# A change to a kernel

A Trainium2 kernel in raw Bass. Each change is traced through the code before it is run; then its result is given, and at the end why.

## The inputs

From the reference program:

~~~python
D_MODEL = 1024
BATCH = 1
SEQ = 256
DEPTH = 2
HEAD_DIM = 64
N_MOBA_HEADS = D_MODEL // (2 * HEAD_DIM)
N_DSA_HEADS = D_MODEL // (2 * HEAD_DIM)
MOBA_WIDTH = N_MOBA_HEADS * HEAD_DIM
DSA_WIDTH = N_DSA_HEADS * HEAD_DIM
MIX_WIDTH = MOBA_WIDTH + DSA_WIDTH
ROPE_THETA = 500000.0
ROPE_DIM = HEAD_DIM // 4
MOBA_BLOCK = 256
MOBA_TOPK = 3
MOBA_Q_CHUNK = 32
N_IDX_HEADS = 8
IDX_DIM = 64
DSA_TOPK = 256
DSA_Q_CHUNK = 64
D_FF = 2816
CONV_WIDTH = 3
NORM_EPS = 1e-6
N_MOD = 6
PROJ_WIDTH = 3 * MOBA_WIDTH + 3 * DSA_WIDTH + N_IDX_HEADS * IDX_DIM + IDX_DIM + N_IDX_HEADS
D_MIX = D_MODEL
S5_WIDTH = D_MIX // 2
S5_GROUP_CH = 16
S5_GROUPS = S5_WIDTH // S5_GROUP_CH
S5_STATE = 64
S5_CHUNK = 128
GLA_WIDTH = D_MIX - S5_WIDTH
GLA_HEADS = 4
GLA_DK = GLA_WIDTH // 2
GLA_HEAD_K = GLA_DK // GLA_HEADS
GLA_HEAD_V = GLA_WIDTH // GLA_HEADS
GLA_GATE_RANK = 16
GLA_GATE_TAU = 16.0
GLA_CHUNK = 64
IN_COLS = S5_WIDTH + 2 * GLA_DK + 2 * GLA_WIDTH + GLA_GATE_RANK
N_EXPERTS = 8
def setup_inputs(seed=0):
    out = dict(first_inputs(seed))
    for name, value in second_inputs(seed + 1).items():
        if name != "x":
            out[name + "_2"] = value
    return out
def setup_inputs(seed=0):
    import zlib
    import numpy as np
    out = dict(_drawn_inputs(seed))
    spreads = {}
    factors = {'g_post_mix': 3.225,
     'g_pre_ffn': 2.961,
     'b_conv': 3.409,
     'g_post_ffn': 4.053,
     'mod_b_2': 3.206,
     's5_lam_re_2': 64.0,
     's5_lam_im_2': 33.832,
     's5_log_dt_2': 35.912,
     's5_b_re_2': 35.408,
     's5_b_im_2': 54.616,
     's5_c_re_2': 43.696,
     's5_c_im_2': 38.544,
     's5_b_glu_2': 64.0,
     'gla_b_alpha_2': 8.0,
     'gla_head_gain_2': 5.808,
     'ln_mix_b_2': 2.721,
     'moe_b_router_2': 5.621,
     'ln_ffn_b_2': 2.839}
    for name, (base, spread) in spreads.items():
        noise = np.random.default_rng([zlib.crc32(name.encode()), seed]).standard_normal(out[name].shape)
        drawn = base * np.exp(spread * noise) if base else spread * noise
        out[name] = jnp.asarray(drawn.astype(out[name].dtype))
    for name, factor in factors.items():
        out[name] = (out[name] * factor).astype(out[name].dtype)
    return out
~~~

## The kernel

This version passes the check below. Parts that the changes do not touch are left out, as marked.

~~~python
import math
import numpy as np
import concourse.bass as bass
from concourse import mybir
F32 = mybir.dt.float32
F32R = mybir.dt.float32r
U8 = mybir.dt.uint8
ALU = mybir.AluOpType
ACT = mybir.ActivationFunctionType
AX = mybir.AxisListType
P = 128
D = 1024
S = 256
NT = S // P
KD = D // P
# ... lines 16 to 23 left out
FF = (2816, 2816, 3584, 3584)
NE = 8
# ... lines 26 to 31 left out
SLOTS = 7
REGION = 20224
SLOT = KD * CW
# ... lines 35 to 50 left out
MW = 2 * CW
GROUPS = FF[3] // MW
CAP = P
OVER = 32
EXTRA = 2 * S // (CAP + 1)
TURNS = NE + EXTRA
assert S <= 2 * CAP
TURN = []
# ... lines 59 to 63 left out
STEP = {what: j for j, what in enumerate(TURN)}
TURNED = {STEP["gate", 1, 1]: 0, STEP["down", GROUPS - 2, 0]: GROUPS - 1} | {STEP["down", g - 1, 1]: g for g in range(1, GROUPS - 1)}
# ... lines 66 to 71 stand in the diff
assert CHUNKS % SLOTS == 0
def by_pool(j):
# ... lines 74 to 116 left out
        self.count, self.at, self.owner = {}, {}, {}
    def of(self, engine):
        return Done(self, engine)
    def until(self, *event):
        return self.sems[event[0]], self.known[event]
    def within(self, r, back, *event):
        name = event[0]
        each = self.known["each", name]
        return self.sems[name], r * each + max(self.known[event] - back * each, 0)
class Done:
    def __init__(self, signals, engine):
        self.signals, self.engine, self.last = signals, engine, None
    def begin(self):
        self.before = dict(self.signals.count)
    def end(self, *names):
        for n in names:
            self.signals.at["each", n] = self.signals.count[n] - self.before.get(n, 0)
# ... lines 134 to 137 left out
        s.at[event] = s.count[name]
# ... lines 139 to 144 left out
        assert event not in s.at, event
        s.count[name] = s.count.get(name, 0) + 16
        s.at[event] = s.count[name]
# ... lines 148 to 155 left out
    kind, l, _, g = key[:4]
    if kind == "down":
        return ("pe_used", "down", l, 0, g)
    return ("pe_tile", "up", l, 0, 2 * g + 1) if key[4] else ("pe_used", "up", l, g)
# ... lines 160 to 211 left out
def program(nc, A, out, sems, known):
    sig = Signals(sems, known)
    until, within = sig.until, sig.within
    sb = lambda name, cols, dt=F32: nc.alloc_sbuf_tensor(name, [P, cols], dt)[:, :]
    parts = {}
    def sb_split(name, cols):
        t = sb(name, cols)
        parts[name] = nc.alloc_sbuf_tensor_at(name + "_part", [P, cols], F32R, offset=nc.sbuf_base - 4 * cols)
        return t
    def split(ap):
        return bass.AP(parts[ap.tensor.name], ap.offset, ap.ap)
    def whole(ap):
        return split(ap).bitcast(F32)
    plan = chunk_plan()
    where = {key: i for i, (key, _) in enumerate(plan)}
    x = sb("x", NT * D).rearrange("p (t d) -> p t d", t=NT)
# ... lines 228 to 234 stand in the diff
    mod_acc = sb("mod_acc", CW)
# ... lines 236 to 242 stand in the diff
    ident = sb("ident_sb", P)
    causal = sb("causal_sb", NT * S).rearrange("p (t s) -> p t s", t=NT)
# ... lines 245 to 248 left out
    before = sb("before_sb", NE * NE).rearrange("p (a b) -> p a b", a=NE)
# ... lines 250 to 262 left out
    moe = sb("moe", 12 * NE * NT).rearrange("p (v t e) -> p v t e", v=12, t=NT)
# ... lines 264 to 266 left out
        def __init__(self, at=0):
# ... lines 268 to 343 left out
    earlier = cm("", n=P)
    iota = cm("", n=CAP)
    xg = cm("", k=KD, n=CAP)
    xg_hi = cm("", k=KD, n=CAP)
    pick = cm("", t=NT, n=CAP)
# ... lines 349 to 352 left out
    moe_hT_hi = cm("", b=2, n=MW)
    moe_y = cm("", n=D)
    over_pick = cm("", t=NT, n=P)
    over_spread = cm("", n=S)
    over_s = cm("", n=P)
    moe_hi = [cm("", n=SLOT) for _ in range(SLOTS - 1)] + [hT.rearrange("p k s -> p (k s)")]
    place = cm("", t=NT, n=TURNS)
# ... lines 360 to 365 left out
    over_y_lo = moe_s
# ... lines 367 to 372 stand in the diff
    junk = ffn_tmp.rearrange("p b s -> p (b s)")
    level_rows = idx_r.rearrange("p b s -> p (b s)")
    psum = [nc.alloc_psum_tensor(f"bank{i}", [P, 512], F32)[:, :] for i in range(8)]
    bank_of = {}
# ... lines 377 to 429 left out
        _, k, n = source(key)
        return slot(key)[:, 0:k * n].rearrange("p (k n) -> p k n", k=k)
    def hi_part(key):
        _, k, n = source(key)
# ... lines 434 to 440 left out
        _, k, n = source(key)
# ... lines 442 to 454 left out
    with nc.Block() as block:
        @block.tensor
        def _(pe):
# ... lines 458 to 461 left out
            def bank(key, freed, among=None):
                among = among or usable[0]
                b = among[turn[0] % len(among)]
                turn[0] += 1
                if user[b]:
                    pe.wait_ge(*until(*user[b]))
                user[b] = freed
                bank_of[key] = b
                return psum[b]
            def transposes(key, freed, pieces, among=None):
                o = bank(key, freed, among)
                for c, piece in pieces:
                    m = nc.tensor.transpose(o[0:piece.shape[1], c:c + P], piece, ident)
                m.then_inc(*done("pe_tile", *key))
# ... lines 476 to 494 left out
                m.then_inc(*done("pe_tile", "columns", l, part))
# ... lines 496 to 500 left out
                m.then_inc(*done("pe_tile", "gate", l, h))
# ... lines 502 to 521 left out
                            m.then_inc(*done("pe_tile", "norm", l, stage, b))
# ... lines 523 to 539 left out
                        m.then_inc(*done("pe_tile", "norm_t", l, t, b))
# ... lines 541 to 552 left out
                        m.then_inc(*done("pe_tile", *key))
# ... lines 554 to 571 left out
                m.then_inc(*done("pe_tile", *key))
# ... lines 573 to 584 left out
                m.then_inc(*done("pe_tile", *key))
# ... lines 586 to 600 left out
                    m.then_inc(*done("pe_tile", *key))
# ... lines 602 to 623 left out
                            m.then_inc(*done("pe_tile", "idx", l, t, n))
# ... lines 625 to 650 left out
                                    m.then_inc(*done("pe_tile", "sc", l, w))
# ... lines 652 to 681 left out
                        m.then_inc(*done("pe_tile", "pv", l, u - 2))
# ... lines 683 to 736 left out
                        m.then_inc(*done("pe_tile", "y", l, "mix"))
# ... lines 738 to 759 left out
                                last.then_inc(*done("pe_tile", "up", l, 0, 2 * g + i))
# ... lines 761 to 788 left out
                                last.then_inc(*(done("pe_tile", "y", l, "ffn") if t else done("pe_used", "y", l, "ffn")))
# ... lines 790 to 817 left out
                norm_tiles(l, "mix", b_turned)
# ... lines 819 to 831 left out
                    m.then_inc(*done("pe_tile", "lg", l))
# ... lines 833 to 841 left out
                                    m.then_inc(*done("pe_tile", "bu", l, u, r))
# ... lines 843 to 864 left out
                                    m.then_inc(*done("pe_tile", "s5o", l, u))
# ... lines 866 to 905 left out
                    m.then_inc(*done("pe_tile", "glu", l, b))
# ... lines 907 to 916 left out
                        m.then_inc(*done("pe_tile", *key))
# ... lines 918 to 934 left out
                            m.then_inc(*done("pe_tile", "off", l, par))
# ... lines 936 to 948 left out
                                    m.then_inc(*done("pe_tile", "lv", l, n, par))
# ... lines 950 to 961 left out
                    m.then_inc(*done("pe_tile", "go", l, t))
# ... lines 963 to 973 left out
            def route():
# ... lines 975 to 978 left out
                for b in range(4):
                    pe.wait_ge(*until("hTd" if b % 2 else "hT", 3, "ffn", b))
# ... lines 981 to 985 left out
                    if b == 1:
                        for t in range(NT):
                            nc.tensor.matmul(halves[0][0:NE, t * P:(t + 1) * P], router_b[0:1, :], ones[0:1, :],
# ... lines 989 to 994 stand in the diff
                for t in range(NT):
                    m = nc.tensor.matmul(logits[:, t * 4 * NE:(t + 1) * 4 * NE].rearrange("p (g c) -> p g c", g=4),
                                         router_out[:, t * P:(t + 1) * P], pieces, start=True, stop=True)
# ... lines 998 to 1014 stand in the diff
                        last = nc.tensor.matmul(z_b, split(spread[:, t * P:(t + 1) * P]), split(y[:, c * 512:(c + 1) * 512]),
                                                start=y is moe_y, stop=y is moe_y_lo)
                    last.then_inc(*done(*event))
                def over_products(j, n, late=False):
# ... lines 1019 to 1021 left out
                    if not late:
                        pe.wait_ge(*loaded(("moe", 3, "wide", j), n, 1))
# ... lines 1024 to 1036 left out
                    else:
                        at = (what == "up") * P
                        for right in rights:
                            for i in range(KD // 2):
                                k = a * (KD // 2) + i
                                for q in range(4):
                                    last = nc.tensor.matmul(psum[2 + g % 2][OVER * q:OVER * (q + 1), at:at + P], over_x[:, k, :],
                                                            right[:, i, q * P:(q + 1) * P], start=k == 0 and right is rights[0],
                                                            stop=k == KD - 1 and right is rights[-1], skip_group_check=True)
# ... lines 1046 to 1051 stand in the diff
                            nc.tensor.matmul(z_b[:, k * OVER:(k + 1) * OVER], x[:, t, k * P:(k + 1) * P], over_pick[:, t, 0:OVER],
                                             start=t == 0, stop=t == NT - 1)
                    for t in range(NT):
                        m = nc.tensor.transpose(z_b[:, S + t * P:S + (t + 1) * P], over_pick[:, t, :], ident)
                    m.then_inc(*done("pe_tile", "over_picked"))
                def body(e, r):
                    now, before_ = turn_waits(e, r)
# ... lines 1059 to 1064 stand in the diff
                                pe.wait_ge(*now("moe_h", g - (1 if wide else 2)))
                            elif before_:
                                pe.wait_ge(*before_("moe_h", GROUPS - 1 - g))
                        if what == "down" and a == 0:
                            pe.wait_ge(*now("moe_hT_lo", g))
                            if g == 0 and before_:
                                pe.wait_ge(*now("moe_y_lo", 1))
                        pe.wait_ge(*now("moe_lo_pool" if by_pool(j) else "moe_lo", j))
                        wh, w = moe_parts(e, j)
                        if what == "down":
                            for i in range(2):
                                hs = slice((2 * a + i) * P, (2 * a + i + 1) * P)
                                for c in range(2):
                                    cs = slice(c * 512, (c + 1) * 512)
# ... lines 1079 to 1091 left out
                            over_products(j + 2, r).then_inc(*done("pe_tile", "over", j + 2))
                            over_products(j + 3, r).then_inc(*done("pe_tile", "over", j + 3))
# ... lines 1094 to 1096 left out
                            nc.tensor.transpose(psum[2 + f % 2][:, 0:P], over_h, ident).then_inc(*done("pe_tile", "over_turned", f))
# ... lines 1098 to 1105 left out
                        if j + wide in Z_AT and before_:
                            i = Z_AT[j + wide]
                            if i == 0:
                                pe.wait_ge(*until("dve_chain", "over_x"))
                                pe.wait_ge(*until("act_chain", "over_spread"))
                            pe.wait_ge(*(now("moe_added", i - 1) if i else now("moe_y_lo", 1)))
                            spread_y(i, "moe_z", i, e)
                        if j == (0 if wide else SPREAD_AT):
                            if e == "loop":
                                pe.wait_ge(*now("moe_added", 3))
                            for t in range(NT):
                                m = nc.tensor.transpose((turn_b if wide else z_b)[:, t * P:(t + 1) * P], pick[:, t, :], ident)
# ... lines 1118 to 1128 stand in the diff
                    nc.tensor.matmul(o[:, part * NE:(part + 1) * NE], ones, sel[:, 0, :], start=True, stop=False)
                    m = nc.tensor.matmul(o[:, part * NE:(part + 1) * NE], lhs, sel[:, 1, :], start=False, stop=True)
                m.then_inc(*done("pe_tile", "places"))
                pe.wait_ge(*until("placed"))
# ... lines 1133 to 1142 left out
                over_products(CHUNKS - 1, n, True).then_inc(*done("pe_tile", "over_done"))
# ... lines 1144 to 1150 left out
                rows_ = (slice(0, 64), slice(64, P))
# ... lines 1152 to 1162 left out
                             start=True, stop=True).then_inc(*done("pe_tile", "cT"))
# ... lines 1164 to 1172 left out
            norm_tiles(0, "mix")
# ... lines 1174 to 1208 left out
                norm_tiles(l, "ffn")
# ... lines 1210 to 1247 left out
        def _(pool):
# ... lines 1249 to 1253 left out
                nc.gpsimd.tensor_copy(eC[:, :, 0:1], s5p[:, l - 2, 1, :].unsqueeze(2)).then_inc(*done("pool_chain", l, "c0"))
                nc.gpsimd.tensor_copy(eS[:, :, 0:1], s5p[:, l - 2, 2, :].unsqueeze(2)).then_inc(*done("pool_chain", l, "s0"))
# ... lines 1256 to 1263 left out
                nc.gpsimd.tensor_tensor(oc, ca, cb, ALU.mult).then_inc(*done("pool_chain", l, k, h0, 0))
                nc.gpsimd.tensor_tensor(ta, sa, sb_, ALU.mult).then_inc(*done("pool_chain", l, k, h0, 1))
                nc.gpsimd.tensor_tensor(os_, sa, cb, ALU.mult).then_inc(*done("pool_chain", l, k, h0, 2))
                nc.gpsimd.tensor_tensor(tb, ca, sb_, ALU.mult).then_inc(*done("pool_chain", l, k, h0, 3))
                pool.wait_ge(*done.prev())
                nc.gpsimd.tensor_tensor(oc, oc, ta, ALU.subtract).then_inc(*done("pool_chain", l, k, h0, 4))
                nc.gpsimd.tensor_tensor(os_, os_, tb, ALU.add).then_inc(*done("pool_chain", l, k, h0, 5))
# ... lines 1271 to 1290 left out
            def mixture():
                def body(e, r):
                    now, _ = turn_waits(e, r)
# ... lines 1294 to 1297 left out
                                pool.wait_ge(*until("pe_tile", "over", j))
# ... lines 1299 to 1308 left out
            def rotate(l, u):
# ... lines 1310 to 1316 left out
                    pool.wait_ge(*until("pe_tile", "s5o", l, u - 4))
                nc.gpsimd.tensor_tensor(h[0], c, g[:, 0], ALU.mult).then_inc(*done("pool_chain", l, "r", u, 0))
                nc.gpsimd.tensor_tensor(p5[:, 0], s, g[:, 1], ALU.mult).then_inc(*done("pool_chain", l, "r", u, 1))
                nc.gpsimd.tensor_tensor(h[1], s, g[:, 0], ALU.mult).then_inc(*done("pool_chain", l, "r", u, 2))
                nc.gpsimd.tensor_tensor(p5[:, 1], c, g[:, 1], ALU.mult).then_inc(*done("pool_chain", l, "r", u, 3))
                pool.wait_ge(*done.prev())
                nc.gpsimd.tensor_tensor(h[0], h[0], p5[:, 0], ALU.subtract).then_inc(*done("pool_chain", l, "r", u, 4))
# ... lines 1324 to 1328 left out
            def variance(l, stage):
                power(stat[:, 58:59], l, "post", stage, 0)
# ... lines 1331 to 1343 stand in the diff
                    power(stat[:, 42 + t:43 + t], l, "post", stage, t)
# ... lines 1345 to 1348 left out
            for l in range(LAYERS):
# ... lines 1350 to 1367 left out
                elif l == 2:
# ... lines 1369 to 1376 stand in the diff
        def _(act):
            done = sig_act
            def tile(*key):
                act.wait_ge(*until("pe_tile", *key))
                return psum[bank_of[key]]
            def run(out_, in_, func, *event, **kw):
                return nc.scalar.activation(out_, in_, func, **kw).then_inc(*done(*event))
            def load(dst, src, *event):
                return act.dma_start(dst, src).then_inc(*done.dma(*event))
# ... lines 1386 to 1392 left out
            def norm_out(l, stage):
                act.wait_ge(*until("scales", l, stage))
                scale, shift = modulation(l, stage)
                for b in (0, 2):
                    p_ = tile("norm", l, stage, b)
                    for i in range(2):
                        k = 2 * b + i
                        name = ("hT", l, stage, b) if i else ("hT_half", l, stage, b)
                        run(hT[:, k, :], p_[:, i * S:(i + 1) * S], ACT.Identity, *name,
                            scale=scale[:, k:k + 1], bias=shift[:, k:k + 1])
            def norm_half(l, t):
                act.wait_ge(*until("scales", l, "mix"))
                scale, shift = modulation(l, "mix")
                for b in (0, 2):
                    act.wait_ge(*until("pe_tile", "norm_t", l, t, b))
                    p_ = psum[bank_of["norm", l, "mix", b]]
                    for i in range(2):
                        k = 2 * b + i
                        name = ("hT", l, "t", t, b) if i else ("hT_half", l, "mix", t, b)
                        run(hT[:, k, t * P:(t + 1) * P], p_[:, i * S + t * P:i * S + t * P + P], ACT.Identity, *name,
                            scale=scale[:, k:k + 1], bias=shift[:, k:k + 1])
            def norm_split(l):
                act.wait_ge(*until("scales", l, "ffn"))
                scale, shift = modulation(l, "ffn")
# ... lines 1417 to 1454 left out
                    act.wait_ge(*until("pe_tile", "in", l, PROJ_ORDER[i - len(in_hi)]))
# ... lines 1456 to 1463 left out
            def mixer_one(l):
# ... lines 1465 to 1512 left out
                for u, (g, t, n) in enumerate(UNITS1):
# ... lines 1514 to 1521 left out
                        act.wait_ge(*until("pe_tile", "pT", l, u - 2))
                    kn = (t + 1) * P
                    heads = unit_heads(t, n)
                    for i, h in enumerate(heads):
                        event = ("att_exp", l, u) if i == len(heads) - 1 else ("act_chain", l, "exp", u, i)
                        run(att_p[:, u % 2, i * kn:(i + 1) * kn], att_s[:, u % 2, i * kn:(i + 1) * kn], ACT.Exp, *event,
                            bias=att_nm[:, u, i:i + 1], accum_out=att_rs[:, g, t, h:h + 1])
# ... lines 1529 to 1538 left out
            def mixer_two(l):
# ... lines 1540 to 1570 left out
                                *(("gla_blocks", l, n, par) if last else ("act_chain", l, "block", n, par, r)))
                for n in (6, 7):
# ... lines 1573 to 1579 stand in the diff
                    run(gD[:, m % 2, :], gD[:, m % 2, :], ACT.Exp, "gla_e", l, half, scale=1.0 / 16)
                    if m == 1:
# ... lines 1582 to 1607 left out
            def load_rows(l, stage):
                if (l, stage) != (0, "mix"):
                    before_ = (l, "mix") if stage == "ffn" else (l - 1, "ffn")
                    act.wait_ge(*(until("x_gained", *before_, 1) if before_[0] >= 2 else until("x_new", *before_)))
                if l < 2:
# ... lines 1613 to 1619 stand in the diff
                    act.wait_ge(*(until("normed", l - 1, "mix", 1) if l > 2 else until("x_new", l - 1, "mix")))
                load(mod_gate[:, 0, :], b[2 * D:3 * D].partition_broadcast(P), f"gate_bias_mix{l}")
                load(mod_gate[:, 1 + l % 2, :], b[5 * D:6 * D].partition_broadcast(P), f"gate_bias_ffn{l}")
            def mixture():
                def leading_part(e, r, j):
                    key = ("moe", 3, e, j)
                    now, before_ = turn_waits(e, r)
                    act.wait_ge(*loaded(key, r, int(e == "wide")))
                    if j >= SLOTS:
                        act.wait_ge(*now("moe_used", j - SLOTS))
                    elif before_:
                        act.wait_ge(*before_("moe_used", j - SLOTS + CHUNKS))
                    hi, w = moe_parts(e, j)
                    run(split(hi), w, ACT.Copy, "moe_hi", j, e)
# ... lines 1634 to 1645 stand in the diff
                def over_silu(g):
                    if g:
                        act.wait_ge(*until("pe_tile", "over", STEP["up", g, 1]))
                        act.wait_ge(*until("dve_chain", "over_h", g - 1))
                    run(over_s, psum[2 + g % 2][:, 0:P], ACT.Silu, "act_chain", "over_silu", g)
                def body(e, r):
                    now, before_ = turn_waits(e, r)
# ... lines 1653 to 1655 left out
                    for j in range(CHUNKS):
# ... lines 1657 to 1661 left out
                        if j in silu:
                            g = silu[j]
                            act.wait_ge(*now("moe_used", STEP["gate", g, 1]))
                            if g:
                                act.wait_ge(*now("moe_h", g - 1))
                            elif before_:
                                act.wait_ge(*before_("moe_h", GROUPS - 1))
# ... lines 1669 to 1671 left out
                        if j == (3 if wide else SPREAD_AT + 3):
                            act.wait_ge(*now("moe_spread_t"))
# ... lines 1674 to 1682 stand in the diff
                            run(split(moe_hT_hi[:, g % 2, :]), psum[4], ACT.Copy, "moe_hT_hi", g, e)
                        if wide and j - 3 in OVER_H:
                            g = OVER_H[j - 3]
                            act.wait_ge(*until("pe_tile", "over_turned", g))
                            run(over_hT[:, g % 2, :], psum[2 + g % 2][:, 0:P], ACT.Copy, "act_chain", "over_hT", g)
                act.wait_ge(*until("pe_tile", "router", 1))
# ... lines 1689 to 1702 stand in the diff
                    run(split(moe_y[:, c * 512:(c + 1) * 512]), y_gated[:, c * 512:(c + 1) * 512], ACT.Copy, "moe_y_last", c)
                act.wait_ge(*until("post", 3, "ffn", "over_y", 1))
# ... lines 1705 to 1730 left out
            def ffn(l):
                groups = ffn_groups(l)
                for g in range(groups):
# ... lines 1734 to 1738 left out
                    for f in (2 * g, 2 * g + 1):
                        p_ = tile("up", l, 0, f)
                        if l < 2:
                            if g:
                                act.wait_ge(*until("up_act", l, 0, f - 2))
                            run(ffn_tmp[:, f % 2, :], p_[:, 0:S], ACT.Identity, "tap", l, f,
                                scale=col(l, "w_conv", 1, 44 + f), bias=col(l, "b_conv", 1, f))
# ... lines 1746 to 1799 left out
            for l in range(LAYERS):
# ... lines 1801 to 1813 left out
                    squares(l, "ffn", (1,))
# ... lines 1815 to 1820 stand in the diff
                    load(iota, A["const_iota"], "const_moe", 1)
# ... lines 1822 to 1827 stand in the diff
                    continue
# ... lines 1829 to 1838 left out
        def _(dve):
            done = sig_dve
            v = nc.vector
            def tile(*key):
                dve.wait_ge(*until("pe_tile", *key))
                return psum[bank_of[key]]
# ... lines 1845 to 1857 left out
            def columns_out(l, part, q0, q1):
                p_ = tile("columns", l, part)[:, 0:2 * ADA].rearrange("p (i q) -> p q i", i=2)
                bias = col(l, "b_ada" if l < 2 else "mod_b_2", 2 * (q1 - q0), 2 * q0).rearrange("p (q i) -> p q i", i=2)
                dst = mod_col[:, l % 2, 2 * q0:2 * q1].rearrange("p (q i) -> p q i", i=2)
                v.tensor_tensor(dst, p_[:, q0:q1, :], bias, ALU.add).then_inc(*done("mod_col", l, part))
            def pick_gate(l, h):
                if h >= 2:
                    dve.wait_ge(*until("pe_tile", "gate", l, h - 2))
# ... lines 1866 to 1873 left out
                v.tensor_tensor(dst, p_, dst, ALU.add).then_inc(*done("mod_gate", l, h))
# ... lines 1875 to 1905 left out
                v.tensor_scalar(xn[:, t, :], x[:, t, :], stat[:, 32 + t:33 + t], None, ALU.mult).then_inc(*done("xn", l, stage, t))
# ... lines 1907 to 2152 left out
            def last_norm(n):
# ... lines 2154 to 2169 left out
                for t, (mu, var, rs) in enumerate(columns):
                    v.scalar_tensor_tensor(xn[:, t, :], x[:, t, :], stat[:, mu:mu + 1], rows[:, 0, :], ALU.subtract, ALU.mult).then_inc(*link())
                    dve.wait_ge(*until("rstd", 3, "post", "ffn", t))
                    after()
                    for c in range(2):
                        sl = slice(c * 512, (c + 1) * 512)
                        v.scalar_tensor_tensor(x[:, t, sl], xn[:, t, sl], stat[:, rs:rs + 1], rows[:, 1, sl], ALU.mult, ALU.add)\
# ... lines 2177 to 2184 stand in the diff
                hot, mine, wide, room, ids = moe[:, 10], moe[:, 11], moe[:, 1, 0, :], moe[:, 1, 1, :], moe[:, 2, 0, :]
                v.scalar_tensor_tensor(rank_of, pl, 1.0, sel, ALU.add, ALU.mult).then_inc(*link())
                v.tensor_copy(total, p_[:, 2 * NE:3 * NE]).then_inc(*link())
                after()
                v.tensor_scalar(rank_of, rank_of, -1.0, None, ALU.add).then_inc(*done("placed"))
                after()
                v.tensor_copy(place[:, :, 0], rank_of[:, :, 0]).then_inc(*link())
# ... lines 2192 to 2265 left out
                def turn_experts():
# ... lines 2267 to 2275 left out
                    v.tensor_tensor(ids, ids, iota[:, 0:NE], ALU.add).then_inc(*link())
                    v.tensor_copy(turns[:, NE - 1:TURNS], stat[:, 52:52 + n]).then_inc(*link())
                    after()
                    v.tensor_copy(turns[:, 1:NE - 1], ids[:, 1:NE - 1]).then_inc(*link())
                    after()
# ... lines 2281 to 2287 stand in the diff
                    v.scalar_tensor_tensor(z, o, weight[:, t, at], z, ALU.mult, ALU.add).then_inc(*done(*event))
                def y_low(now, e):
                    for c in range(2):
                        cs = slice(c * 512, (c + 1) * 512)
                        dve.wait_ge(*now("moe_y", c))
                        v.tensor_tensor(split(moe_y_lo[:, cs]), psum[6 + c], whole(moe_y[:, cs]), ALU.subtract).then_inc(*done("moe_y_lo", c, e))
# ... lines 2294 to 2301 stand in the diff
                    v.tensor_tensor(split(w), w, whole(hi), ALU.subtract).then_inc(*done("moe_lo", j, e))
                def over_x_parts():
                    dve.wait_ge(*until("pe_tile", "over_picked"))
                    after()
                    p_ = psum[5][:, 0:S].rearrange("p (k n) -> p k n", k=KD)
                    scale = scale_col[:, 1, :].unsqueeze(2).broadcast_to([P, KD, OVER])
                    shift = mod_col[:, 1, 24:24 + KD].unsqueeze(2).broadcast_to([P, KD, OVER])
                    v.tensor_tensor(over_x, p_, scale, ALU.mult).then_inc(*link())
                    after()
                    v.tensor_tensor(over_x, over_x, shift, ALU.add).then_inc(*done("dve_chain", "over_x"))
                def over_product(g):
                    dve.wait_ge(*until("pe_tile", "over", STEP["up", g, 1]))
                    dve.wait_ge(*until("act_chain", "over_silu", g))
# ... lines 2315 to 2317 left out
                def body(e, r):
                    now, before_ = turn_waits(e, r)
# ... lines 2320 to 2322 left out
                    for j in range(CHUNKS):
# ... lines 2324 to 2347 left out
                        if e == "first":
# ... lines 2349 to 2354 left out
                            if j == 21:
                                turn_experts()
# ... lines 2357 to 2362 stand in the diff
                            dve.wait_ge(*now("moe_spread_t"))
# ... lines 2364 to 2367 left out
                def residual(i):
# ... lines 2369 to 2373 left out
                    v.tensor_tensor(xn[:, t, sl], xn[:, t, sl], gate[:, sl], ALU.mult).then_inc(*link())
                    after()
# ... lines 2376 to 2388 stand in the diff
                    body("loop", r)
                done.end("moe_lo", "moe_added", "moe_h", "moe_hT_lo", "moe_pick_one", "moe_y_lo", "moe_xg_lo")
                body("wide", n)
                dve.wait_ge(*within(n, 1, "moe_used", CHUNKS - 1, "wide"))
                halves = [slice(c * 512, (c + 1) * 512) for c in range(2)]
                for c, cs in enumerate(halves):
                    v.tensor_tensor(y_gated[:, cs], psum[6 + c], gate[:, cs], ALU.mult).then_inc(*done("post", 3, "ffn", "y", c))
# ... lines 2396 to 2819 left out
~~~

## The check

Each version is built for the chip and then run in the instruction-level simulator with its race detector on. The run must end, and the outputs must be finite and agree with the reference within bounds. A version can fail by a data race, a semaphore race, a deadlock, NaN or inf, wrong values, a read of memory that it has not written, or a refusal by the build. The simulator fills memory that was never written with NaN and refuses most reads of bytes that still belong to an earlier tile.

## Change 1, to the kernel above

~~~diff
--- before.py
+++ after.py
@@ -66,6 +66,7 @@
 PICKED = STEP["up", GROUPS - 1, 1]
 Z_AT = {3 + i: i for i in range(4)}
 SPREAD_AT = 7
+OVER_AT = STEP["up", GROUPS - 2, 1]
 RESIDUAL_AT = {STEP["down", 1 + i, 1]: i for i in range(4)}
 OVER_H = {STEP["up", g, 0] + 2: g for g in range(GROUPS)}
 assert CHUNKS % SLOTS == 0
@@ -228,7 +229,7 @@
     xn = sb_split("xn", NT * D).rearrange("p (t d) -> p t d", t=NT)
     hT = sb_split("hT", KD * S).rearrange("p (k s) -> p k s", k=KD)
     ring = sb_split("ring", SLOTS * SLOT)
-    mod_gate = sb("mod_gate", 3 * D).rearrange("p (m d) -> p m d", m=3)
+    mod_gate = sb_split("mod_gate", 3 * D).rearrange("p (m d) -> p m d", m=3)
     mod_col = sb("mod_col", 2 * 48).rearrange("p (b c) -> p b c", b=2)
     fused = sb("fused", 2 * KD).rearrange("p (b c) -> p b c", b=2)
     scale_col = sb("scale_col", 2 * KD).rearrange("p (b c) -> p b c", b=2)
@@ -236,7 +237,7 @@
     gate_pick = sb("gate_pick", 4 * P).rearrange("p (b c) -> p b c", b=4)
     ada_rows = sb("ada_rows_sb", ADA)
     c_wide = sb("c_wide", KD * (AT + 32)).rearrange("p (k c) -> p k c", k=KD)
-    rows = sb("rows", 2 * D).rearrange("p (m d) -> p m d", m=2)
+    rows = sb_split("rows", 2 * D).rearrange("p (m d) -> p m d", m=2)
     ffn_rows = sb_split("ffn_rows", 8 * S)
     hf = ffn_rows[:, 0:4 * S].rearrange("p (b s) -> p b s", b=4)
     ffn_tmp = ffn_rows[:, 4 * S:8 * S].rearrange("p (b s) -> p b s", b=4)
@@ -367,6 +368,8 @@
     over_x = ffn_rows[:, 1024:1280].rearrange("p (k n) -> p k n", k=KD)
     over_hT = ffn_rows[:, 1280:1536].rearrange("p (b n) -> p b n", b=2)
     over_iota = gate_pick[:, 0, :]
+    xm_hi, xm_lo = mod_gate[:, 0:NT, :], rows
+    last_rows = ffn_rows.rearrange("p (m d) -> p m d", m=2)
     y_gated = xg.rearrange("p k n -> p (k n)")
     over_gated = xg_hi.rearrange("p k n -> p (k n)")[:, 0:512]
     turns = nc.alloc_sbuf_tensor("turns", [P, TURNS], mybir.dt.int32)[:, :]
@@ -989,6 +992,10 @@
                                              start=False, stop=False, skip_group_check=True)
                     if b >= 2:
                         m.then_inc(*done("pe_tile", "router", b - 2))
+                for i in range(4):
+                    c, t = i // 2, i % 2
+                    transposes(("xm", i), ("hTd", 3, "moe", i), [(q * P, hT[:, 4 * c + q, t * P:(t + 1) * P]) for q in range(4)],
+                               ((0, 1, 2, 4)[i],))
                 pe.wait_ge(*until("router_out", 1))
                 pe.wait_ge(*until("logits", 1))
                 pieces = ident.rearrange("p (g c) -> p g c", g=4)[:, :, 0:NE]
@@ -998,17 +1005,27 @@
                 m.then_inc(*done("pe_tile", "logits"))
             def mixture():
                 up_b, pick_b, y_b, turn_b, z_b = psum[0:4], psum[2:4], psum[6:8], psum[4], psum[5]
+                def gather(o, part, b, *event):
+                    for i in range(4):
+                        k = 4 * b + i
+                        for t in range(NT):
+                            m = nc.tensor.matmul(o[:, i * CAP:(i + 1) * CAP], split(part[:, t, k * P:(k + 1) * P]), split(pick[:, t, :]),
+                                                 start=t == 0, stop=t == NT - 1)
+                    m.then_inc(*done("moe_picked", *event))
                 def pick_tiles(e, r):
                     if e == "start":
-                        pe.wait_ge(*until("x_gained", 3, "mix", 1))
+                        pe.wait_ge(*until("hT", 3, "moe", 3))
+                    elif e == "first":
+                        pe.wait_ge(*until("dve_chain", "over_x"))
+                        pe.wait_ge(*until("act_chain", "over_spread"))
                     pe.wait_ge(*(until("moe_pick_one", 1, e) if r is None else within(r, 0, "moe_pick_one", 1, e)))
                     for b in range(2):
-                        for i in range(4):
-                            k = 4 * b + i
-                            for t in range(NT):
-                                m = nc.tensor.matmul(pick_b[b][:, i * CAP:(i + 1) * CAP], x[:, t, k * P:(k + 1) * P], pick[:, t, :],
-                                                     start=t == 0, stop=t == NT - 1)
-                        m.then_inc(*done("moe_picked", b, e))
+                        gather((y_b if e == "start" else pick_b)[b], xm_hi, b, b, e)
+                    if e == "start":
+                        pe.wait_ge(*until("hTd", 3, "moe", 3))
+                    gather(z_b, xm_lo, 0, 2, e)
+                    if e == "start":
+                        gather(turn_b, xm_lo, 1, 3, e)
                 def spread_y(i, *event):
                     t, c = i // 2, i % 2
                     for y in (moe_y, moe_y_lo):
@@ -1046,6 +1063,7 @@
                     return last
                 def over_picked():
                     pe.wait_ge(*until("dve_chain", "over_pick"))
+                    pe.wait_ge(*until("x_gained", 3, "mix", 1))
                     pe.wait_ge(*until("moe_spread", "first"))
                     for k in range(KD):
                         for t in range(NT):
@@ -1059,6 +1077,7 @@
                     wide = e == "wide"
                     for j, (what, g, a) in enumerate(TURN):
                         if j < 2:
+                            pe.wait_ge(*(before_("moe_xg_hi", j) if before_ else until("moe_xg_hi", j, "start")))
                             pe.wait_ge(*(before_("moe_xg_lo", j) if before_ else until("moe_xg_lo", j, "start")))
                         if what == "gate" and a == 0:
                             if g >= (1 if wide else 2):
@@ -1118,11 +1137,14 @@
                             m.then_inc(*done("moe_spread_t", e))
                         if j == PICKED and not wide:
                             pick_tiles(e, r)
-                            if e == "first":
-                                over_picked()
+                        if j == PICKED + 1 and not wide:
+                            pe.wait_ge(*now("moe_xg_hi", 0))
+                            gather(pick_b[0], xm_lo, 1, 3, e)
+                        if j == OVER_AT and e == "first":
+                            over_picked()
                 pe.wait_ge(*until("chosen"))
                 pe.wait_ge(*until("const_moe", 1))
-                o = bank(("places",), ("placed",))
+                o = bank(("places",), ("placed",), (3,))
                 sel = moe[:, 8]
                 nc.tensor.matmul(o[:, 0:NE], earlier, sel[:, 0, :], start=True, stop=True)
                 for part, lhs in ((1, earlier), (2, ones)):
@@ -1331,13 +1353,14 @@
                 power(stat[:, 14:15], l, "post", stage, 1)
             def gains(l, stage):
                 nl, nstage = (l, "ffn") if stage == "mix" else (l + 1, "mix")
+                gb_ = last_rows if (l, stage) == (3, "mix") else rows
                 pool.wait_ge(*until(f"rows_{stage}{l}", 1))
                 pool.wait_ge(*(until("hT_lo", l, 3) if (l, stage) == (2, "mix") else until("normed", l, stage, 1)))
                 for t in range(NT):
                     pool.wait_ge(*(until("pe_tile", "norm", nl, nstage, 3) if t else until("norm_turned", nl, nstage)))
-                    nc.gpsimd.tensor_tensor(x[:, t, :], x[:, t, :], rows[:, 0, :], ALU.mult).then_inc(*done("pool_chain", l, stage, "gain", t))
+                    nc.gpsimd.tensor_tensor(x[:, t, :], x[:, t, :], gb_[:, 0, :], ALU.mult).then_inc(*done("pool_chain", l, stage, "gain", t))
                     pool.wait_ge(*done.prev())
-                    nc.gpsimd.tensor_tensor(x[:, t, :], x[:, t, :], rows[:, 1, :], ALU.add).then_inc(*done("x_gained", l, stage, t))
+                    nc.gpsimd.tensor_tensor(x[:, t, :], x[:, t, :], gb_[:, 1, :], ALU.add).then_inc(*done("x_gained", l, stage, t))
             def powers(l, stage):
                 nl, nstage = (l, "ffn") if stage == "mix" else (l + 1, "mix")
                 for t in range(NT):
@@ -1369,8 +1392,10 @@
                     variance(l, "ffn")
                     gains(l, "ffn")
                 else:
+                    pool.wait_ge(*until("normed", l, "mix", 1))
+                    nc.gpsimd.memset(xn, 0.0).then_inc(*done("x_gained", l, "mix", 2))
+                    pool.wait_ge(*until("moe_used", 1, "first"))
                     gains(l, "mix")
-                    nc.gpsimd.memset(xn, 0.0).then_inc(*done("x_gained", l, "mix", 2))
                     mixture()
                     variance(l, "ffn")
         @block.scalar
@@ -1573,7 +1598,8 @@
                     token_out(n)
                 gelu(0)
                 token_out(4)
-                load_rows(l, "mix")
+                if l == 2:
+                    load_rows(l, "mix")
                 act.wait_ge(*until("gla_zero", l))
                 for m, half in enumerate([P] + LEVELS[:-1]):
                     act.wait_ge(*until("gla_d", l, half))
@@ -1613,7 +1639,7 @@
                     load(rows[:, 0, :], A["g_post_" + stage][l].partition_broadcast(P), f"rows_{stage}{l}", 0)
                 else:
                     for i, g in enumerate("gb"):
-                        load(rows[:, i, :], A[f"ln_{stage}_{g}_2"][l - 2].partition_broadcast(P), f"rows_{stage}{l}", i)
+                        load((last_rows if (l, stage) == (3, "mix") else rows)[:, i, :], A[f"ln_{stage}_{g}_2"][l - 2].partition_broadcast(P), f"rows_{stage}{l}", i)
             def load_gate_bias(l):
                 b = A["b_ada"][l] if l < 2 else A["mod_b_2"][l - 2]
                 if l:
@@ -1634,12 +1660,7 @@
                 def picked(e, r):
                     for b in range(2):
                         act.wait_ge(*(until("moe_picked", b, e) if r is None else within(r, 0, "moe_picked", b, e)))
-                        for i in range(4):
-                            k = 4 * b + i
-                            run(xg[:, k, :], psum[2 + b][:, i * CAP:(i + 1) * CAP], ACT.Identity, "moe_xg", k, e,
-                                scale=scale_col[:, 1, k:k + 1], bias=mod_col[:, 1, 24 + k:25 + k])
-                        act.wait_ge(*(until("moe_xg", 4 * b + 3, e) if r is None else within(r, 0, "moe_xg", 4 * b + 3, e)))
-                        run(split(xg_hi[:, 4 * b:4 * b + 4, :]), xg[:, 4 * b:4 * b + 4, :], ACT.Copy, "moe_xg_hi", b, e)
+                        run(split(xg_hi[:, 4 * b:4 * b + 4, :]), psum[(6 if e == "start" else 2) + b].rearrange("p (k n) -> p k n", k=4), ACT.Copy, "moe_xg_hi", b, e)
                 def y_out(*name):
                     for c in range(2):
                         run(split(moe_y[:, c * 512:(c + 1) * 512]), psum[6 + c], ACT.Copy, *name[:1], c, *name[1:])
@@ -1674,9 +1695,9 @@
                             run(split(last_spread if wide else spread), psum[4 if wide else 5][:, 0:S], ACT.Copy, "moe_spread", e)
                         if j == CHUNKS - 1 and not wide:
                             picked(e, r)
-                            if e == "first":
-                                act.wait_ge(*until("pe_tile", "over_picked"))
-                                run(split(over_spread), psum[5][:, S:2 * S], ACT.Copy, "act_chain", "over_spread")
+                        if j == OVER_AT + 3 and e == "first":
+                            act.wait_ge(*until("pe_tile", "over_picked"))
+                            run(split(over_spread), psum[5][:, S:2 * S], ACT.Copy, "act_chain", "over_spread")
                         if j in turned:
                             g = turned[j]
                             act.wait_ge(*now("moe_turned", g))
@@ -1689,14 +1710,14 @@
                 for j in range(3):
                     leading_part("first", None, j)
                 picked("start", None)
-                load_rows(3, "ffn")
                 body("first", None)
                 act.wait_ge(*until("turns"))
                 n = act.value_load(turns[0:1, 0:1], min_val=NE - 2, max_val=TURNS - 2)
                 done.begin()
                 with act.Fori(0, n) as r:
                     body("loop", r)
-                done.end("moe_hi", "moe_xg", "moe_xg_hi", "moe_y", "moe_silu", "moe_spread", "moe_hT_hi")
+                done.end("moe_hi", "moe_xg_hi", "moe_y", "moe_silu", "moe_spread", "moe_hT_hi")
+                load_rows(3, "ffn")
                 body("wide", n)
                 for c in range(2):
                     act.wait_ge(*until("post", 3, "ffn", "y", c))
@@ -1815,6 +1836,7 @@
                 if l < 3:
                     norm_split(l)
                 else:
+                    load_rows(l, "mix")
                     norm_out(l, "ffn")
                 if l == 3:
                     load(earlier, A["const_earlier"], "const_moe", 0)
@@ -1822,6 +1844,10 @@
                     p_ = tile("router", 0)
                     for g in range(2):
                         run(router_out[32 * g:32 * g + NE, :], p_[32 * g:32 * g + NE, 0:S], ACT.Copy, "router_out", g)
+                    for i in range(4):
+                        c, t = i // 2, i % 2
+                        p_ = tile("xm", i)
+                        run(split(xm_hi[:, t, c * 512:(c + 1) * 512]), p_, ACT.Copy, "hT", 3, "moe", i)
                     act.wait_ge(*until("moe_shift"))
                     run(moe[:, 7], moe[:, 6], ACT.Exp, "moe_exp")
                     mixture()
@@ -2177,8 +2203,16 @@
                             .then_inc(*done("post", 3, "ffn", "out", 2 * t + c))
             def mixture():
                 sel, cb = moe[:, 8], moe[:, 9]
+                def x_low(i):
+                    c, t = i // 2, i % 2
+                    cs = slice(c * 512, (c + 1) * 512)
+                    dve.wait_ge(*until("hT", 3, "moe", i))
+                    v.tensor_tensor(split(xm_lo[:, t, cs]), psum[bank_of["xm", i]], whole(xm_hi[:, t, cs]), ALU.subtract)\
+                        .then_inc(*done("hTd", 3, "moe", i))
                 v.memset(place, 0.0).then_inc(*link())
                 v.memset(weight, 0.0).then_inc(*link())
+                for i in range(2):
+                    x_low(i)
                 p_ = tile("places")
                 pl = p_[:, 0:NT * NE].rearrange("p (t e) -> p t e", t=NT)
                 rank_of, total, over, rank = moe[:, 6], moe[:, 0, 0, :], moe[:, 4, 0, :], moe[:, 5, 0, :]
@@ -2281,7 +2315,7 @@
                     v.tensor_scalar(turns[:, 0:1], rank[:, NE - 1:NE], NE - 2.0, None, ALU.add).then_inc(*done("turns"))
                 def picks(e, at):
                     for t in range(NT):
-                        v.tensor_scalar(pick[:, t, :], iota, place[:, t, at], None, ALU.is_equal).then_inc(*done("moe_pick_one", t, e))
+                        v.tensor_scalar(split(pick[:, t, :]), iota, place[:, t, at], None, ALU.is_equal).then_inc(*done("moe_pick_one", t, e))
                 def add_z(i, at, o, *event):
                     t, c = i // 2, i % 2
                     z = xn[:, t, c * 512:(c + 1) * 512]
@@ -2294,8 +2328,9 @@
                 def x_part(e, r):
                     for b in range(2):
                         ks = slice(4 * b, 4 * b + 4)
-                        dve.wait_ge(*(until("moe_xg_hi", b, e) if r is None else within(r, 0, "moe_xg_hi", b, e)))
-                        v.tensor_tensor(split(xg[:, ks, :]), xg[:, ks, :], whole(xg_hi[:, ks, :]), ALU.subtract).then_inc(*done("moe_xg_lo", b, e))
+                        dve.wait_ge(*(until("moe_picked", 2 + b, e) if r is None else within(r, 0, "moe_picked", 2 + b, e)))
+                        p_ = psum[5] if b == 0 else psum[4 if e == "start" else 2]
+                        v.tensor_copy(split(xg[:, ks, :]), p_.rearrange("p (k n) -> p k n", k=4)).then_inc(*done("moe_xg_lo", b, e))
                 def low_part(j, e, now):
                     dve.wait_ge(*now("moe_hi", j))
                     hi, w = moe_parts(e, j)
@@ -2357,6 +2392,8 @@
                             if j == 27:
                                 last_columns()
                                 after()
+                            if j == OVER_AT + 3:
+                                over_x_parts()
                         if wide_ and j in RESIDUAL_AT:
                             residual(RESIDUAL_AT[j])
                         if j == CHUNKS // 2 and not wide_:
@@ -2376,13 +2413,15 @@
                     v.scalar_tensor_tensor(x[:, t, sl], x[:, t, sl], ALPHA, xn[:, t, sl], ALU.mult, ALU.add).then_inc(*done("post", 3, "ffn", "residual", i))
                 assert EXTRA == 3
                 picks("start", slice(0, 1))
+                for i in (2, 3):
+                    x_low(i)
                 for j in range(3):
                     low_part(j, "first", lambda *ev: until(*ev, "first"))
-                x_part("start", None)
+                    if j == 0:
+                        x_part("start", None)
                 wide_expert()
                 dve.wait_ge(*until("x_gained", 3, "mix", 2))
                 body("first", None)
-                over_x_parts()
                 n = dve.value_load(turns[0:1, 0:1], min_val=NE - 2, max_val=TURNS - 2)
                 done.begin()
                 with dve.Fori(0, n) as r:
~~~

### Trace

1. The hunks, in order.
 - Constants: `OVER_AT = STEP["up", GROUPS - 2, 1]`.
 - SBUF: `mod_gate` and `rows` gain F32R twins at the same bytes. `xm_hi` is `mod_gate[:, 0:2, :]`, `xm_lo` is `rows`, and `last_rows` is all of `ffn_rows`.
 - PE route: four transposes of `hT` go into banks 0, 1, 2, 4.
 - PE mixture: `gather` works from `xm_hi`/`xm_lo`. The start gathers use banks 6, 7, 5, 4; later ones use 2, 3, 5 and 2 again. New waits are on `moe_xg_hi`. `over_picked` moves to OVER_AT and `places` is pinned to bank 3.
 - Pool: the xn memset comes first. `gains(3,"mix")` comes after `moe_used 1 first` and reads `last_rows`.
 - ACT: `load_rows(3,"mix")` moves later and fills `last_rows`. `picked` becomes one copy per half. `over_spread` moves. `load_rows(3,"ffn")` moves behind the `Fori`. The xm_hi copies are added.
 - DVE: `x_low` is added, `picks` writes F32R, `x_part` copies from PSUM, and `over_x_parts` moves into the body.

2. Shapes. `SLOT` equals hT's 8*256 = 2048 columns, so CW = 256, MW = 512, GROUPS = 3584/512 = 7. With gate, up and down, two halves each, CHUNKS = 42, and 42 % 7 = 0 satisfies the assert. `ffn_rows` has 8*256 = 2048 = 2*D columns, so the `last_rows` view fits. `xm_hi` and `xm_lo` hold 2*1024 each. No SBUF grows: the twins are placed over existing bytes.

3. Is the xm value right? Piece `hT[:, 4c+q, t*P:(t+1)*P]` is features by tokens, and its transpose lands at `q*P` of the bank: tokens by 512 features. ACT writes hi to `xm_hi[:, t, c*512:...]`, and DVE writes bank minus hi. hT already carries scale and shift, so dropping `scale=`/`bias=` from `picked` agrees. An empty column of `pick` now gives zero instead of shift. The spread uses the same pick, so that column adds nothing.

4. Are the bytes of `mod_gate` free? The bias loads use index 0 for mix and `1 + l % 2` for ffn: index 2 at l = 3, index 1 at l = 2. xm_hi takes 0 and 1. The mix gate of layer 3 was consumed before the norm that made hT, and PE waits for `hT 3 ffn` before these transposes. Index 2 stays intact for `gate`.

5. PSUM at start. The gather into 4 would overwrite xm piece 3. Hi gathers wait `until("hT", 3, "moe", 3)`; lo gathers wait `until("hTd", 3, "moe", 3)`. Both readers of bank 4 have finished before `gather(turn_b, ...)`. Banks 0 and 1 were likewise released before the body. Norm banks were read before route's waits on hT/hTd, and the logits reader precedes `chosen`, which PE awaits.

6. PSUM in a turn. Bank 5 is written at PICKED by `gather(z_b, xm_lo, 0, 2, e)`. For "first", waits on `over_x` and `over_spread` come before it, so over_picked's content has been read. Bank 2 is gathered twice, with `now("moe_xg_hi", 0)` between. ACT's copy is the reader there, so the second write is ordered.

7. Does that wait deadlock? `TURNED` puts group 6's transposes at ("down",5,0), which follows ("up",6,1): PICKED = 37, down 5 = 38, 39, down 6 = 40, 41. PE stops in step 38 until ACT runs `picked` at its j = 41. By then ACT needs `moe_used` up to 35 and `moe_turned 5`; its wait on `moe_turned 6` at j = 41 stands behind `picked`. All printed code from `pick_tiles` to the end of the step holds no turning block, so those transposes are issued earlier in step 38 than the gather. No cycle shows.

8. Pool order. PE's `over_picked` needs `x_gained 3 mix 1`; Pool gives it after `moe_used 1 first`, long before OVER_AT. DVE's wait on `x_gained 3 mix 2` is met by the memset, now the first increment of the three. `known` follows the traced count, so the values are consistent.

9. Who writes `rows` while it is xm_lo? The (2,"ffn") rows are read by Pool before the layer 3 norm. `load_rows(3,"mix")` now targets `last_rows`. The remaining writer is `load_rows(3, "ffn")`, which takes the `rows` branch and fills both halves. In the earlier code it ran before the body, when rows served no matmul.

10. Who reads xm_lo last? `pick_tiles` runs in every non-wide turn, so the last `loop` turn gathers for the wide expert. On PE: gathers 0 and 1 from xm_hi, gather 2 from xm_lo in step 37, then in step 38 `pe.wait_ge(*now("moe_xg_hi", 0))` and `gather(pick_b[0], xm_lo, 1, 3, e)`. This reads `rows` columns 512 to 1023 of both t.

11. What does ACT wait for between that turn and the load? At j = 41 it runs `picked`: wait `moe_picked 0`, issue `moe_xg_hi 0`; wait `moe_picked 1`, issue `moe_xg_hi 1`. It never waits on `moe_picked` 2 or 3; only DVE's `x_part` does. The loop then ends and `load_rows(3, "ffn")` follows. Its only wait is `until("x_gained", 3, "mix", 1)`, met during the first turn.

12. Could an earlier wait cover gather 3? It starts only after `moe_xg_hi 0`, which ACT itself issues at j = 41. Anything PE signals after it (step 38's later work, `moe_used` 39 to 41) would be needed. The latest printed need of ACT is `moe_used 35` and `moe_turned 6`, both ahead of the gather. Is `moe_y` in the way? PE waits `now("moe_y_lo", 1)` in the following turn before spreading, so a turn's y is copied in the next body, and for the last loop turn that is `body("wide", n)`, after load_rows. Some lines of ACT's body are left out, but the order of `picked`, turned and over_hT up to the body's end is printed.

13. So the DMA writes `rows` with nothing ordering it behind PE's reads of the same bytes. ACT and PE are independent queues. The DMA needs about 2 µs to complete by the Trainium skill's DMA page, so the gather may often win in time, but no semaphore says so. For gather 2, `moe_turned 6` is later on PE, whose matmuls complete in order, so that read is covered.

14. A second place: `load_rows(3,"mix")` writes `last_rows`, whose upper half is `junk`. Whether a wait separates it from ACT's last use of `junk` depends on lines left out. No claim is made.

15. Operand legality. Gathers read `xm_hi`, `xm_lo` and `pick` through F32R views, and each last writer used `split(...)`. PSUM is touched only by PE, ACT and DVE, and `x_low` has one PSUM input. Nothing to refuse shows.

16. Weighing. Values, banks and waits hold elsewhere. The missing order between the last turn's `gather(pick_b[0], xm_lo, 1, 3, e)` and the moved `load_rows(3, "ffn")` exists on every schedule, and the race detector should report it: a data race on `rows`.

Verdict before the run: it fails with a data race (chance of passing: 12 in 100).

### Result

The version failed with a data race.

~~~text
PsumBankConflict: PSUM bank conflict (core 0): DVE READ(bank5) and the earlier Activation READ(bank5) both use PSUM bank 5, partitions 0-31, and nothing orders them: the earlier instruction is Activation instruction #751 and engine DVE is only synchronized with Activation instructions through #750.
Prior Instruction I-15259 : ACT Activation wait:S[pe_tile]>=412 out=[dt.float32r@region_part_56_set+7176:[[20224, 128], [1, 256]]] in=[dt.float32@bank5_set+256:[[512, 128], [1, 256]], 0, 1, 0] func=ActivationFunctionType.Copy  update:S[act_chain]++1
Current Instruction I-18987 : DVE TensorTensor wait:S[moe_lo]>=30 out=[dt.float32@ffn_rows_set+1024:[[2048, 128], [1, 256]]] in=[dt.float32@bank5_set:[[512, 128], [1, 256]], dt.float32@scale_col_set+8:[[16, 128], [1, 8], [0, 32]]] op=AluOpType.mult  update:S[dve_chain]++1
~~~

## Trying a fix

The message pairs two reads of bank 5, partitions 0-31. Activation #751 is the `over_spread` copy of columns 256 to 511; the DVE multiply in `over_x_parts` reads columns 0 to 255. Both wait for PE's `over_picked`, and DVE knows ACT only through #750. The change's `if j == OVER_AT + 3: over_x_parts()` puts the multiply beside the copy instead of after the body. Disjoint columns do not separate readers of one bank. DVE must wait for `over_spread`; ACT waiting for the trailing DVE would hold up more. The same lack of order stands at the moved `load_rows(3, "ffn")`, as steps 10 to 13 found: it needs the last loop turn's `moe_picked` 3, which is `within(n, 1, ...)` after the loop.

~~~diff
--- before.py
+++ after.py
@@ -1718,4 +1718,5 @@
                     body("loop", r)
                 done.end("moe_hi", "moe_xg_hi", "moe_y", "moe_silu", "moe_spread", "moe_hT_hi")
+                act.wait_ge(*within(n, 1, "moe_picked", 3, "loop"))
                 load_rows(3, "ffn")
                 body("wide", n)
@@ -2338,4 +2339,5 @@
                 def over_x_parts():
                     dve.wait_ge(*until("pe_tile", "over_picked"))
+                    dve.wait_ge(*until("act_chain", "over_spread"))
                     after()
                     p_ = psum[5][:, 0:S].rearrange("p (k n) -> p k n", k=KD)
~~~

The new DVE wait puts the ACT read of bank 5 before the DVE read. ACT needs only `over_picked` for that copy, so no cycle appears. The ACT wait puts the last gather from `rows` before the DMA; that gather needs `moe_xg_hi` 0, already issued. With n turns done, the count is (n - 1) times each turn's plus the loop event's own. A hidden fault in later turns or in the wide body is the main risk. Chance of passing: 77 in 100.

The patched version passed the check.

The run confirms that the patch as a whole passes; it was not run on a chip. The DVE wait cures the bank 5 fault, giving up only the overlap of the two reads and making the `over_picked` wait redundant. The ACT wait holds the `rows` load until the last loop turn's gather; no run tested either hunk alone. Its count rests on PE's loop lines, which are left out. No other place to mend shows in the printed lines.

## Why change 1 failed

The deciding rule is in the Trainium skill's PSUM page: two engines that access one bank and quadrant at the same time collide even when both only read, whatever the columns. PE's waits on `over_x` and `over_spread` protect its later gather, not one reader from the other. On a chip, reads that overlap in time raise `PSUM_COLLISION` and mostly return wrong data. The kernel before the change placed the copy at the turn's end and the multiply after the body; what ordered them there is not in the printed lines.

The trace in hindsight. The outcome was reached by a wrong cause: the trace blamed `rows`, the message bank 5. Step 6 decided the miss: it noted that `over_picked`'s content "has been read" but never set its two readers against each other. Step 16 is false in "Values, banks and waits hold elsewhere". The race of steps 9 to 13 is likely real, but no run reported it; the patched version orders that load behind the gather. Step 9 is loose where it puts Pool's reads of the (2, "ffn") rows before "the layer 3 norm": `gains` waits for PE's (3, "mix") norm tiles, so these reads come after that layer's first norm. Steps 7, 10, 12 and 13 rest on the left-out order of `TURN` (37, 38). Step 14's doubt is not named by the message.

To carry over. When a change moves readers of one PSUM bank and quadrant on two engines, check the readers against each other as well as against the writer: one shared producer wait does not order them, and disjoint columns do not help.
